# A change to a kernel

A Trainium2 kernel in Tile. Each change is traced through the code before it is run; then its result is given, and at the end why.

## The inputs

From the reference program:

~~~python
D_MODEL = 1024
BATCH = 1
SEQ = 256
DEPTH = 1
SSM_WIDTH = D_MODEL // 2
SSM_GROUP = 16
SSM_GROUPS = SSM_WIDTH // SSM_GROUP
SSM_STATE = 64
NSA_HEADS = 8
NSA_KV_GROUPS = 2
HEADS_PER_GROUP = NSA_HEADS // NSA_KV_GROUPS
HEAD_DIM = 64
NSA_WIDTH = NSA_HEADS * HEAD_DIM
CMP_STRIDE = 16
CMP_BLOCK = 2 * CMP_STRIDE
CMP_HIDDEN = 2 * HEAD_DIM
SEL_BLOCK = 64
SEL_TOP_K = 16
WINDOW = 512
Q_BLOCK = 128
D_FF = 4 * D_MODEL
N_MIXERS = 2
KV_WIDTH = 3 * 2 * NSA_KV_GROUPS * HEAD_DIM
IN_WIDTH = SSM_WIDTH + NSA_WIDTH + KV_WIDTH + 3 * NSA_HEADS + N_MIXERS * D_MODEL
EPS = 1e-6
NEG_INF = -1e30
FORCE_BONUS = 1e4
DEPTH_2 = 2
N_RET_LAYERS = (DEPTH_2 + 1) // 2
N_MLA_LAYERS = DEPTH_2 // 2
MIX_WIDTH = D_MODEL
MEM_LEN = 256
MEM_HEADS = 4
MEM_HEAD_DIM = 64
MEM_WIDTH = MEM_HEADS * MEM_HEAD_DIM
TOK_WIDTH = MIX_WIDTH - MEM_WIDTH
RET_HEADS = 6
RET_DK = 128
RET_DV = TOK_WIDTH // RET_HEADS
RET_CHUNK = 128
RET_IN = 4 * TOK_WIDTH + MEM_WIDTH
MLA_HEADS = 6
MLA_NOPE = 64
def setup_inputs(seed=0):
    out = dict(first_inputs(seed))
    for name, value in second_inputs(seed + 1).items():
        if name != "x":
            out[name + "_2"] = value
    return out
def setup_inputs(seed=0):
    import zlib
    import numpy as np
    out = dict(_drawn_inputs(seed))
    spreads = {}
    factors = {'norm1_g': 4.948,
     'ssm_a_re': 200.0,
     'ssm_b_re': 3.183,
     'ssm_b_im': 3.204,
     'ssm_c_re': 3.229,
     'ssm_c_im': 3.231,
     'ssm_b_glu': 26.531,
     'cmp_pe_k': 8.0,
     'q_norm_g': 8.0,
     'k_norm_g': 8.0,
     'mem_norm_2': 64.0,
     'ret_head_norm_2': 200.0,
     'mla_q_norm_2': 62.401,
     'mla_kv_norm_2': 52.096,
     'cmp_pe_v': 3.073,
     'norm2_g': 3.197,
     'norm_gains_2': 5.163,
     'ret_log_decay_2': 2.906}
    for name, (base, spread) in spreads.items():
        noise = np.random.default_rng([zlib.crc32(name.encode()), seed]).standard_normal(out[name].shape)
        drawn = base * np.exp(spread * noise) if base else spread * noise
        out[name] = __import__('jax').numpy.asarray(drawn.astype(out[name].dtype))
    for name, factor in factors.items():
        out[name] = (out[name] * factor).astype(out[name].dtype)
    return out
~~~

## The kernel

This version passes the check below. Parts that the changes do not touch are left out, as marked.

~~~python
from contextlib import ExitStack, nullcontext
import numpy as np
import concourse.bass as bass
import concourse.tile as tile
from concourse import mybir
from concourse.masks import make_identity
F32 = mybir.dt.float32
F32R = mybir.dt.float32r
I32 = mybir.dt.int32
AF = mybir.ActivationFunctionType
ALU = mybir.AluOpType
PSUM = bass.MemoryType.PSUM
P = 128
# ... lines 14 to 18 left out
def _matrices():
    m = {}
    o1, o2, o3, o4 = 512, 1024, 1792, 1816
# ... lines 22 to 51 left out
MATS = _matrices()
def _unit_table():
    t, off = {}, 0
    for name, (_, _, K, N, uk, un) in MATS.items():
        nk = K // P
# ... lines 57 to 61 left out
UNITS, WTOTAL = _unit_table()
def _weights(inputs):
    parts = []
    for name, (src, pick, K, N, uk, un) in MATS.items():
# ... lines 66 to 72 left out
def _layout(inputs):
# ... lines 74 to 82 left out
    st = lambda x: np.ascontiguousarray(x[0].reshape(16, P).T)
# ... lines 84 to 98 left out
    for n, k in enumerate(("ssm_c_re", "ssm_c_im")):
# ... lines 100 to 107 left out
    pe = lambda x: x[0].reshape(16, P).T
# ... lines 109 to 112 left out
    a["pos"] = np.ascontiguousarray(f["positions_2"].reshape(2, P).T)
# ... lines 114 to 118 left out
def _constants():
# ... lines 120 to 124 left out
    c["btab"] = np.ascontiguousarray(bt.astype(np.float32))
# ... lines 126 to 133 left out
    c["vld"] = np.ascontiguousarray((t >= 31).astype(np.float32).reshape(2, P).T)
    r = np.arange(P)
    mk = ((r[:, None] // 16) == np.arange(8)[None, :]).astype(np.float32)
    c["vmask"] = np.ascontiguousarray(mk)
    d = np.arange(384, dtype=np.float32)[None, :] - P - t[:P, None]
    c["rl"] = np.ascontiguousarray(np.stack([np.maximum(d, 0), np.maximum(-d, 0)], axis=1))
    inv = [1.0 / (10000.0 ** (np.arange(0, n, 2, dtype=np.float64) / n)) for n in (128, 32)]
# ... lines 141 to 150 stand in the diff
        self.tc, self.nc, self.i, self.out, self.ctx = tc, tc.nc, ins, out, ctx
        self.dbg = {}
        ec = ctx.enter_context
        self.cp = ec(tc.tile_pool(name="cp", bufs=1))
        self.wp = ec(tc.tile_pool(name="wp", bufs=1))
        self.xp = self.np = None
        self.mrs = [None, None]
        self.un = 0
        self.hp = ec(tc.tile_pool(name="hp", bufs=1))
        self.pp = ec(tc.tile_pool(name="pp", bufs=1, space=PSUM))
        self.have, self.subs, self.copies, self.left = {}, {}, {}, {}
        order = [key for name in ("u", "q", "kvb", "kva", "mg") for key in UNITS if key[0] == name]
        self.ahead = dict(zip(order, order[1:]))
        self.n = 0
    def nm(self, s):
        self.n += 1
        return f"{s}_{self.n}"
    def ps(self, tag, bufs=None):
        b = {"mm": 2, "tr": 2}.get(tag, 1)
        return self.pp.tile([P, 512], F32, tag=tag, name=self.nm(tag), bufs=b)
    def sb(self, pool, shape, tag, dt=F32, bufs=1):
        return pool.tile(list(shape), dt, tag=tag, name=self.nm(tag), bufs=bufs)
# ... lines 173 to 175 left out
    def mm(self, out, l, r, start, stop, **kw):
        self.nc.tensor.matmul(out, l, r, start=start, stop=stop, **kw)
    def tr(self, out, src):
        n = src.shape[0]
        self.nc.tensor.transpose(out, src, self.idn[:n, :n])
    def unit(self, name, n, k):
# ... lines 182 to 185 left out
        if a is not None and a not in self.have and self.have[key][1] == 2:
# ... lines 187 to 192 left out
    def load(self, key, parts=1):
        nc = self.nc
        off, uk, un = UNITS[key]
        w = uk * un
# ... lines 197 to 207 left out
        src = self.i["wts"][off:off + P * w].rearrange("(p n) -> p n", p=P)
# ... lines 209 to 216 left out
    def raw_unit(self, name, n, k):
        off, uk, un = UNITS[name, n, k]
# ... lines 219 to 222 left out
    def mm3(self, out, x, w, start, stop):
        (xh, xl), (wh, wl) = x, w
        self.mm(out, xh, wh, start, False)
        self.mm(out, xh, wl, False, False)
        self.mm(out, xl, wh, False, stop)
    def proj(self, out, name, n, hT, w=None):
        _, _, K, _, uk, un = MATS[name]
        nk = K // P
# ... lines 231 to 236 left out
    def split(self, hi, lo, src):
        self.nc.scalar.copy(hi, src)
        self.nc.vector.tensor_sub(lo, src, hi.bitcast(F32))
    def rsqrt(self, pool, ms, n, tag="rs"):
        rows = ms.shape[0]
# ... lines 242 to 275 left out
        pt = self.ps("tr")
# ... lines 277 to 280 left out
    def norm(self, pool, t, g, spool=None, sq=None):
        nc = self.nc
        hi = self.sb(self.hp, [P, 8, P], f"hTh{t}", F32R)
        lo = self.sb(self.hp, [P, 8, P], f"hTl{t}", F32R)
# ... lines 285 to 292 left out
    def resid(self, pool, t, acc, gain=None, tag=None):
# ... lines 294 to 313 left out
            pt = self.ps("tr")
# ... lines 315 to 324 left out
    def ffn(self, pool, t, hT, rstd, up, down, nch, width):
        nc = self.nc
        acc = [self.ps(f"acc{2 * t}"), self.ps(f"acc{2 * t + 1}")]
        nb = width // P
        total = nch * nb
        prev = None
        for j in range(nch + 1):
            cur = None
            if j < nch:
                pm = self.ps("mm")
# ... lines 335 to 344 left out
                pt = self.ps("tr")
# ... lines 346 to 350 left out
                cur = (hh, hl)
# ... lines 352 to 362 left out
            prev = cur
        return acc
    def mix_out(self, t, hT, name):
        if hT[0].shape[2] > P:
            hT = [x[:, :, t * P:(t + 1) * P] for x in hT]
        acc = [self.ps(f"acc{2 * t}"), self.ps(f"acc{2 * t + 1}")]
# ... lines 369 to 391 left out
        for _ in self.drive_gen(gens, lag):
# ... lines 393 to 401 left out
    def sincos(self, pool, ang, sn, cs, n, after=None):
        nc, v = self.nc, self.nc.vector
        MAGIC = 12582912.0
        two = 2.0 * np.pi
        parts, rest = [], two
        for _ in range(4):
# ... lines 408 to 416 left out
        src = ang
        for c in parts:
            v.scalar_tensor_tensor(m, k, -c, src, op0=ALU.mult, op1=ALU.add)
            src = m
# ... lines 421 to 433 left out
        nc.scalar.activation(a, a, AF.Tanh, scale=GC)
        nc.vector.tensor_scalar(a, a, 0.5, 0.5, op0=ALU.mult, op1=ALU.add)
        nc.vector.tensor_mul(out, a, y)
    def ssm_setup(self, pool, np_):
# ... lines 438 to 440 left out
        def sb(s, tag):
            if list(s) != [P, 16]:
                return self.sb(pool, s, tag)
            used[0] += 1
            return small[:, used[0] - 1, :]
        sp = sb([P, 48], "sp")
        nc.sync.dma_start(sp, self.i["sp"])
        ar, ai, ldt = sp[:, 0:16], sp[:, 16:32], sp[:, 32:48]
        self.sB = sb([P, 4, 2, P], "sB")
# ... lines 450 to 458 left out
        Bt = sb([P, 2, 16, 16], "Bt")
        At = sb([P, 2, 16, 8], "At")
        for T in (Bt, At):
            v.memset(T[:, 0, :, 0:1], 1.0)
            v.memset(T[:, 1, :, 0:1], 0.0)
        sn, cs = sb([P, 16], "sn"), sb([P, 16], "cs")
# ... lines 465 to 472 left out
        def ext(T, n, ec, es):
            bc = lambda e: e.unsqueeze(2).to_broadcast([P, 16, n])
            t1, t2 = self.sb(pool, [P, 16, n], "cstt", bufs=2), self.sb(pool, [P, 16, n], "cstt", bufs=2)
            a, b = T[:, 0, :, 0:n], T[:, 1, :, 0:n]
            v.tensor_mul(t1, a, bc(ec))
            v.tensor_mul(t2, b, bc(es))
            v.tensor_sub(T[:, 0, :, n:2 * n], t1, t2)
            v.tensor_mul(t1, a, bc(es))
            v.tensor_mul(t2, b, bc(ec))
            v.tensor_add(T[:, 1, :, n:2 * n], t1, t2)
        abr, abi, nr = sb([P, 16], "abr"), sb([P, 16], "abi"), sb([P, 16], "nr")
        v.tensor_mul(abr, self.r, cs)
        v.tensor_mul(abi, self.r, sn)
        v.tensor_scalar_add(nr, abr, -1.0)
        self.r2 = sb([P, 16], "r2")
        v.tensor_mul(self.r2, self.r, self.r)
        g = nc.gpsimd
        bc = lambda x: x.unsqueeze(2).to_broadcast([P, 16, 32])
        def mac(e, out, x, y, op, pin=False):
            u1 = self.K0.rearrange("p i (a c) -> p (i a) c", c=32) if e is g else self.sB1[:, 0:2].rearrange("p i n (a c) -> p (i n a) c", c=32)
# ... lines 493 to 497 left out
        self.sB1 = self.sb(pool, [P, 4, 2, P], "sB1")
        self.K0 = sb([P, 4, P], "K0")
        bs = self.sb(np_, [P, 2, 16, 32], "PT", bufs=2)
# ... lines 501 to 507 left out
        v.reciprocal(den, den)
# ... lines 509 to 513 left out
        v.tensor_mul(fi, nr, ai)
        v.tensor_mul(t1, abi, ar)
        v.tensor_sub(fi, fi, t1)
        v.tensor_mul(fi, fi, den)
        nfi = sb([P, 16], "nfi")
# ... lines 519 to 525 stand in the diff
        C0, C1 = ([self.sC[:, m, n] for n in (0, 1)] for m in (0, 1))
        mac(g, C0[0], cr, (fr, fi), 1)
        mac(g, C0[1], cr, (fi, fr), -1)
        yield
        ab = self.sb(np_, [P, 2, 16, 32], "PT", bufs=2)
# ... lines 531 to 535 left out
        sq(e[0], e[1], cs, sn)
        for T, steps in ((Bt, (1, 2, 4, 8)), (At, (1, 2, 4))):
            for n in steps:
                ext(T, n, *e)
                if not (T is At and n == 4):
# ... lines 541 to 543 left out
        self.Bt, self.At = Bt, At
# ... lines 545 to 547 left out
        for n in (0, 1):
            pt = self.ps("tr")
            for i in range(4):
                self.tr(pt[:, i * P:(i + 1) * P], ab[n][:, 4 * i:4 * i + 4, :].rearrange("p j c -> p (j c)"))
            nc.scalar.copy(self.sB1[:, :, n, :], pt.rearrange("p (i s) -> p i s", i=4))
        yield
        g.memset(self.K0, 0.0)
        pt = self.ps("tr")
        for i in range(4):
            for n in (0, 1):
                for jj in range(4):
                    j = 4 * i + jj
                    self.mm(pt[32 * jj:32 * jj + 32, 32 * i:32 * i + 32], bs[n][:, j, :], self.sC[:, 0, n, j, :], n == 0, n == 1, tile_position=(0, 32 * jj))
# ... lines 561 to 568 stand in the diff
        sb = lambda s, tag: self.sb(pool, s, tag)
        pos = sb([P, 2], "pos")
        posi = self.sb(pool, [P, 2], "posi", I32)
        nc.sync.dma_start(posi, self.i["pos"])
        inv = sb([P, 80], "inv")
# ... lines 574 to 576 left out
        for t in (0, 1):
            v.tensor_scalar_mul(ang[:, 80 * t:80 * t + 80], inv, pos[:, t:t + 1])
        self.rsn = self.sb(self.cp, [P, 160], "rsn")
        self.rcs = self.sb(self.cp, [P, 160], "rcs")
# ... lines 581 to 658 stand in the diff
        y = self.sb(pool, [P, 256], "sy")
        u = self.uT[:, i].rearrange("p a t -> p (a t)")
        nc.vector.scalar_tensor_tensor(y, u, self.sdb[:, i:i + 1], yps[:, 0:256], op0=ALU.mult, op1=ALU.add)
        self.gelu(pool, y, [P, 256], "sg", u)
    def ssm_glu(self, pool):
# ... lines 664 to 667 left out
        for i in range(4):
            pm = self.ps("mm")
            for k in range(4):
                self.mm(pm[:, :256], w[:, k, P * i:P * i + P], self.uT[:, k].rearrange("p a t -> p (a t)"), k == 0, k == 3)
            th = self.sb(pool, [P, 256], ("sy", "sga")[i % 2])
            nc.scalar.activation(th, pm[:, :256], AF.Tanh, scale=0.5, bias=hb[:, i:i + 1])
            nc.vector.tensor_scalar(th, th, 0.5, 0.5, op0=ALU.mult, op1=ALU.add)
            nc.vector.tensor_mul(th, th, self.uT[:, i].rearrange("p a t -> p (a t)"))
            nat = lambda x: x[:, i, :].rearrange("p (t a) -> p a t", a=2)
            self.split(nat(self.ysh), nat(self.ysl), th.rearrange("p (a t) -> p a t", a=2))
    def nsa_setup(self, pool):
        nc, v = self.nc, self.nc.vector
        sb = lambda s, tag, b=1: self.sb(pool, s, tag, bufs=b)
        self.ngt = sb([P, 4], "ngt")
# ... lines 682 to 689 stand in the diff
        pe = sb([P, 2, 16], "cpe")
        nc.sync.dma_start(pe, self.i["cpe"])
        for i in (0, 1):
            nc.gpsimd.memset(self.XT[i][:, 256:], 0.0)
            nc.gpsimd.tensor_copy(self.XT[i][:, 256:272], pe[:, i, :])
    def head_norm(self, pool, src, n):
        nc, v = self.nc, self.nc.vector
        sq = self.sb(pool, [P, 2, 256], "ns1", bufs=2).rearrange("p a k -> p (a k)")
        nc.scalar.activation(sq[:, :n * 64], src, AF.Square, scale=0.125)
        ms = self.sb(pool, [P, 8], "nms", bufs=2)
        v.tensor_reduce(ms[:, :n], sq[:, :n * 64].rearrange("p (h d) -> p h d", h=n), axis=mybir.AxisListType.X, op=ALU.add)
        v.tensor_scalar_add(ms[:, :n], ms[:, :n], EPS)
        r = self.rsqrt(pool, ms[:, :n], n, tag="nr")
        s3 = src.rearrange("p (h d) -> p h d", h=n)
        nc.gpsimd.tensor_mul(s3, s3, r.unsqueeze(2).to_broadcast([P, n, 64]))
    def proj_then(self, out, name, n, hT, todo, after=1):
        for k, _ in enumerate(self.proj(out, name, n, hT)):
# ... lines 707 to 711 left out
    def block1_proj(self, sp, pool, t):
# ... lines 713 to 716 left out
        tok = slice(t * P, (t + 1) * P)
        todo = []
        def flip(src, n):
            pt = self.ps("tr")
            for c in range(n):
                self.tr(pt[:, c * P:(c + 1) * P], src[:, c * P:(c + 1) * P])
            return pt
        pm = self.ps("mm")
        yield from self.proj(pm, "u", 0, hT)
        u = self.sb(pool, [P, 512], "q", bufs=2)
        nc.scalar.mul(u, pm, r)
        def u_rest(u=u):
            v.tensor_copy(self.uT[:, :, :, 64 * t:64 * t + 64], flip(u, 4).rearrange("p (c t a) -> p c a t", c=4, a=2))
        todo.append(u_rest)
        pm = self.ps(f"acc{t}")
        yield from self.proj_then(pm, "q", 0, hT, todo, 0)
        q = self.sb(pool, [P, 512], "q", bufs=2)
# ... lines 734 to 740 stand in the diff
        hr = self.sb(pool, [P, 1], "hr", bufs=2)
        v.tensor_scalar_mul(hr, r, 0.5)
        cmpx = self.sb(pool, [P, 512], "q", bufs=2)[:, :256]
        nc.scalar.mul(cmpx, pm[:, :256], r)
        nc.scalar.activation(self.gts[:, t, :], pm[:, 256:280], AF.Tanh, scale=hr)
        v.tensor_scalar(self.gts[:, t, :], self.gts[:, t, :], 0.5, 0.5, op0=ALU.mult, op1=ALU.add)
        def c_rest(cmpx=cmpx):
            pt = flip(cmpx, 2)
            for i in (0, 1):
                src = pt[:, i * P:(i + 1) * P].rearrange("p (a b) -> p b a", b=2)
                for par in (0, 1):
                    for g in (0, 1):
                        o = self.XT[i][64 * par:64 * par + 64, P * g + 64 * t:P * g + 64 * t + 64]
                        s = src[64 * g:64 * g + 64, par, :]
                        (nc.scalar.copy if par else v.tensor_copy)(o, s)
        todo.append(c_rest)
        pm = self.ps(f"acc{2 + t}")
        yield from self.proj_then(pm, "kva", 0, hT, todo, 0)
        k = self.sb(pool, [P, 512], "q", bufs=2)[:, :256]
        nc.scalar.mul(k, pm[:, :256], r)
        nc.scalar.mul(self.V[:, t, :], pm[:, 256:], r)
        self.head_norm(pool, k, 4)
# ... lines 763 to 769 stand in the diff
            pm = self.ps("mm")
            yield from self.proj_then(pm, "mg", n, hT, todo)
            nc.scalar.activation(self.th[t][:, 512 * n:512 * n + 512], pm, AF.Tanh, scale=hr)
    def compress(self, pool):
        nc, v = self.nc, self.nc.vector
        sb = lambda s, tag, b=1: self.sb(pool, s, tag, bufs=b)
        XT, ngt = self.XT, self.ngt
# ... lines 777 to 780 left out
        ph = self.ps("tr")
        for o in range(16):
            for i in (0, 1):
                self.mm(ph[64 * i:64 * i + 48, :P], XT[i][:, o:o + 8 * 47 + 1:8], self.w1[i][:, o, :], o == 0, o == 15, tile_position=(0, 64 * i))
        for i in (0, 1):
            nc.scalar.copy(H[64 * i:64 * i + 48, :], ph[64 * i:64 * i + 48, :P])
        yield
        pt = self.ps("tr")
# ... lines 789 to 793 left out
        v.tensor_add(h0, p3[:, :, :32], cb.to_broadcast([P, 2, 32]))
# ... lines 795 to 797 left out
        hk = sb([P, 2, 16], "hk")
        v.memset(hk, 0.0)
        v.tensor_copy(hk[:, :, :15], hid[0])
        pt = self.ps("tr")
        for g in (0, 1):
            self.mm(pt[:16, 64 * g:64 * g + 64], hk[:, g, :], cw2[:, :64], True, True)
        kc = sb([P, 128], "s8", 2)[:16]
        nc.scalar.copy(kc, pt[:16, :128])
        sq = sb([P, 128], "s8", 2)[:16]
        nc.scalar.activation(sq, kc, AF.Square, scale=0.125)
        ms = sb([16, 2], "kcm")
        v.tensor_reduce(ms, sq.rearrange("p (h d) -> p h d", h=2), axis=mybir.AxisListType.X, op=ALU.add)
        v.tensor_scalar_add(ms, ms, EPS)
        r = self.rsqrt(pool, ms, 2, tag="nr")
        k3 = kc.rearrange("p (h d) -> p h d", h=2)
# ... lines 813 to 823 stand in the diff
        pt = self.ps("tr")
        self.mm(pt[:, :64], hv.rearrange("p a g c -> p (a g c)"), cw2[:, 64:], True, True)
        yield
        vm = sb([P, 8], "vm")
        nc.sync.dma_start(vm, self.i["vmask"])
        self.vblk = sb([P, 8, 64], "vblk")
        v.tensor_mul(self.vblk, pt[:, :64].unsqueeze(1).to_broadcast([P, 8, 64]), vm.unsqueeze(2).to_broadcast([P, 8, 64]))
        bc = sb([P, 256], "btab", 2).rearrange("p (t c) -> p t c", t=2)
        nc.sync.dma_start(bc, self.i["bc"])
        vld = sb([P, 2], "vld")
        nc.sync.dma_start(vld, self.i["vld"])
        self.PcT = sb([P, 256], "PcT")
# ... lines 836 to 842 stand in the diff
            v.tensor_reduce(mx, s, axis=mybir.AxisListType.X, op=ALU.max)
            v.tensor_sub(s, s, mx.unsqueeze(2).to_broadcast([P, 8, 16]))
            nc.scalar.activation(s, s, AF.Exp)
            sm = sb([P, 8], "csm", 2)
            v.tensor_reduce(sm, s, axis=mybir.AxisListType.X, op=ALU.add)
            v.reciprocal(sm, sm)
            gv = self.gts[:, t, 0:8].rearrange("p (g c) -> p c g", g=2)
            v.scalar_tensor_tensor(sm.rearrange("p (c g) -> p c g", g=2), sm.rearrange("p (c g) -> p c g", g=2), vld[:, t:t + 1], gv, op0=ALU.mult, op1=ALU.mult)
            v.tensor_mul(s, s, sm.unsqueeze(2).to_broadcast([P, 8, 16]))
# ... lines 852 to 905 stand in the diff
        for b in (0, 1):
            for g in (0, 1):
                rows = slice(64 * g, 64 * g + 64)
                cols = slice(P * b + 64 * g, P * b + 64 * g + 64)
                self.mm(o[rows, 0:256], self.V[:, 0, cols], PT[g][:, b, 0, :], False, False, tile_position=(0, 64 * g))
            for g in (0, 1):
                rows = slice(64 * g, 64 * g + 64)
                cols = slice(P * b + 64 * g, P * b + 64 * g + 64)
                self.mm(o[rows, P:256], self.V[:, 1, cols], PT[g][:, b, 1, P:], False, b == 1, tile_position=(0, 64 * g))
        self.nc.vector.tensor_copy(self.yn[:, c, :], o[:, :256])
    def mem_prep(self, pool):
        nc, v = self.nc, self.nc.vector
        self.mem = self.new_mix()
        for t in (0, 1):
            mT = self.sb(self.np, [P, 8, P], "memT", bufs=1)
            nc.sync.dma_start(mT, self.i["memT"][t])
            hi, lo = (x[:, :, t * P:(t + 1) * P] for x in self.mem)
            g = self.gain(2)
            for c in range(8):
                self.tc.keep_in_program_order(nc.scalar.mul(hi[:, c, :], mT[:, c, :], g[:, c:c + 1]))
                v.scalar_tensor_tensor(lo[:, c, :], mT[:, c, :], g[:, c:c + 1], hi[:, c, :].bitcast(F32), op0=ALU.mult, op1=ALU.subtract)
                if c % 4 == 3:
                    yield
            if self.mrs[t] is None:
                self.mrs[t] = self.norm_stats(pool, mT, f"mrs{t}", pin=True)
                yield
    def memory(self, pool, l, mkT, mv, tags):
        nc = self.nc
        def one(t):
            pm = self.ps(tags[t])
            yield from self.proj(pm, f"mk{l}", 0, [x[:, :, t * P:(t + 1) * P] for x in self.mem])
            mk = self.sb(pool, [P, 256], "qm", bufs=2)
            nc.scalar.mul(mk, pm[:, :256], self.mrs[t])
            nc.scalar.mul(mv[:, t, :], pm[:, 256:], self.mrs[t])
            pt = self.ps("tr")
# ... lines 941 to 944 left out
    def nsa_chain(self, pool):
        yield from self.compress(pool)
        yield
        yield from self.nsa_heads(pool)
    def order(self, D, st, S, N, sp):
        for k in range(3):
            next(D)
# ... lines 952 to 968 left out
    def block1_mix(self):
        nc, v, tc = self.nc, self.nc.vector, self.tc
        with ExitStack() as es:
# ... lines 972 to 974 left out
            with ExitStack() as es2:
                sp = es2.enter_context(tc.tile_pool(name="b1s", bufs=1))
                np_ = es2.enter_context(tc.tile_pool(name="b1n", bufs=1))
                self.uT = self.sb(sp, [P, 4, 2, P], "uT")
# ... lines 979 to 981 left out
                st = self.ssm_setup(sp, np_)
# ... lines 983 to 987 left out
                S = self.ssm_steps(sp)
# ... lines 989 to 999 left out
            def merge(t):
# ... lines 1001 to 1003 left out
                for n in (0, 1):
# ... lines 1005 to 1007 left out
                        pm = self.ps("mm")
# ... lines 1009 to 1012 left out
                    pt = self.ps("tr")
# ... lines 1014 to 1016 left out
                    lo = ml[:, 4 * n:4 * n + 4, :].rearrange("p c t -> p (c t)")
                    nc.scalar.mul(ho, pt, 0.5)
                    v.scalar_tensor_tensor(lo, pt, 0.5, ho.bitcast(F32), op0=ALU.mult, op1=ALU.subtract)
                acc = yield from self.mix_out(t, (mh, ml), "wo")
# ... lines 1021 to 1025 left out
    def stage1(self, pool, t):
        self.flush(pool, t)
        h, r = self.norm(pool, t, self.gain(1))
        acc = yield from self.ffn(pool, t, h, r, "up", "dn", 8, 512)
        self.resid(pool, t, acc)
        yield from self.stage_ffn(pool, t, 0, 0, t == 1)
    def stage_ffn(self, pool, t, l, i, leave=False):
        b = 3 + 6 * l + 4 * i
        h, r = self.norm(pool, t, self.gain(b))
        acc = yield from self.ffn(pool, t, h, r, f"gu{l}{i}", f"fd{l}{i}", 11, 256)
# ... lines 1036 to 1040 left out
    def run(self):
# ... lines 1042 to 1052 left out
        with ExitStack() as es:
            pool = es.enter_context(self.tc.tile_pool(name="f1", bufs=1))
            self.xp = es.enter_context(self.tc.tile_pool(name="f1x", bufs=1))
# ... lines 1056 to 1071 left out
    def attention(self, pool, heads, stags, otags):
        nc, v = self.nc, self.nc.vector
        n = len(heads)
        ss, PTs, o = {}, {}, None
        for i in range(n + 3):
            if i < n:
                q, k = heads[i][0:2]
                sp = self.ps(stags[i % len(stags)])
                kw = {"tile_position": (heads[i][4], 0)} if heads[i][4] is not None else {}
                for t in (0, 1):
                    self.mm(sp[:, 256 * t:256 * t + 256], q[:, t * P:(t + 1) * P], k, True, True, **kw)
                mn, sm = self.sb(pool, [P, 2], "amn", bufs=4), self.sb(pool, [P, 2], "asm", bufs=4)
                s = ss[i] = self.sb(pool, [P, 2, 256], "as", bufs=3)
                v.tensor_reduce(mn, sp.rearrange("p (t k) -> p t k", t=2), axis=mybir.AxisListType.X, op=ALU.max, negate=True)
                for t in (0, 1):
                    nc.scalar.activation(s[:, t, :], sp[:, 256 * t:256 * t + 256], AF.Exp, bias=mn[:, t:t + 1], accum_out=sm[:, t:t + 1])
                v.reciprocal(sm, sm)
                v.tensor_mul(s, s, sm.unsqueeze(2).to_broadcast([P, 2, 256]))
            if 2 <= i < n + 2:
                s = ss.pop(i - 2)
                pt = self.ps("tr")
# ... lines 1093 to 1095 left out
                PTs[i - 2] = PT = self.sb(pool, [P, 512], "aPT", bufs=3)
                nc.scalar.copy(PT, pt)
            if i >= 3 and heads[i - 3][3] is not None:
# ... lines 1099 to 1102 left out
                for kt in (0, 1):
                    for m, (vv, rows) in enumerate(vs):
                        kw = {"tile_position": (0, rows.start)} if len(vs) > 1 else {}
                        self.mm(o[rows, :256], vv(kt), PTs[first + m][:, 256 * kt:256 * kt + 256], kt == 0, kt == 1, **kw)
                self.split(out[0], out[1], o[:, :256])
            yield
    def mem_heads(self, qmT, mkT, mv, mix):
        heads = []
        for c in (0, 1):
            vs = [(lambda kt, h=2 * c + g: mv[:, kt, 64 * h:64 * h + 64], slice(64 * g, 64 * g + 64)) for g in (0, 1)]
            for g in (0, 1):
                rows = slice(64 * g, 64 * g + 64)
                out = tuple(m[:, 6 + c, :] for m in mix) if g else None
                heads.append((qmT[rows, c, :], mkT[rows, c, :], vs, out, 64 * g))
        return heads
    def qm_evac(self, pool, t, src, qmT):
# ... lines 1119 to 1122 left out
        nc.scalar.mul(qm, src, r8)
        pt = self.ps("tr")
        for c in (0, 1):
            self.tr(pt[:, c * P:(c + 1) * P], qm[:, c * P:(c + 1) * P])
        nc.vector.tensor_copy(qmT[:, :, t * P:(t + 1) * P], pt[:, :256].rearrange("p (c t) -> p c t", c=2))
    def layer_mix(self, l):
        tc = self.tc
# ... lines 1130 to 1136 stand in the diff
                    acc = yield from (W if t == 0 else self.mix_out(t, mix, f"wo{l}"))
                    self.resid(pool, t, acc, self.gain(3 + 6 * l + 3))
                    yield from self.stage_ffn(pool, t, l, 1)
                    if l == 0:
                        yield from self.stage_ffn(pool, t, 1, 0, t == 1)
                self.xp = es2.enter_context(tc.tile_pool(name=f"f2{l}x", bufs=1))
                self.un, self.XB = 0, XB2[l]
                F = self.drive_gen([tail(0), tail(1)])
                if l == 0:
                    for _ in range(16):
                        next(F)
                    self.weave(F, self.mem_prep(pool))
                self.weave(F)
                self.xp = None
    def decay(self, pool, mp):
# ... lines 1152 to 1157 left out
        for h in range(6):
# ... lines 1159 to 1163 left out
            self.D.append(d)
            yield
        for _ in range(8):
            yield
        for d in self.D:
            self.tc.keep_in_program_order(nc.scalar.activation(d, d, AF.Exp))
    def new_mix(self):
        return [self.sb(self.np, [P, 8, 256], f"mx{i}", F32R) for i in (0, 1)]
    def retention(self, pool):
        nc, v, g = self.nc, self.nc.vector, self.nc.gpsimd
        sb = lambda s, tag, b=1, dt=F32: self.sb(pool, s, tag, dt, bufs=b)
# ... lines 1175 to 1177 left out
        qkT = [sb([P, 6, 256], "qT"), sb([P, 6, 256], "kT")]
        V = sb([P, 2, 768], "V")
        sg = [sb([P, 768], f"sg{t}") for t in (0, 1)]
        hT = [None, None]
        tab = lambda T, t, n: T[:, 80 * t:80 * t + 64].unsqueeze(1).to_broadcast([P, n, 64])
        def proj_a(t):
            self.flush(pool, t)
            hT[t], self.rs[t] = self.norm(pool, t, self.gain(3 + 2))
            pm = self.ps("mm")
# ... lines 1187 to 1191 left out
            for i, nm in enumerate(("rq", "rk")):
                r = (self.rs[t], rk)[i]
                for n in (0, 1):
                    pm = self.ps(("mm", f"acc{t}")[n])
# ... lines 1196 to 1199 left out
                    o3 = t2.rearrange("p (h d) -> p h d", d=128)
# ... lines 1201 to 1205 left out
                        pt = self.ps("tr")
# ... lines 1207 to 1211 left out
                pm = self.ps(("mm", f"acc{t}")[n])
# ... lines 1213 to 1218 left out
                pm = self.ps("mm")
# ... lines 1220 to 1227 left out
        ys = {}
        def heads():
            for n in (0, 1):
                yp = [self.ps("acc1"), self.ps("acc3")]
                for hh in range(3):
                    h = 3 * n + hh
                    sp = self.ps("acc0" if h % 2 == 0 else "acc2")
                    S = sb([P, 2, 256], "as", 3).rearrange("p a b -> p (a b)")
# ... lines 1236 to 1258 left out
        def gate(t):
            tok = slice(t * P, (t + 1) * P)
# ... lines 1261 to 1263 left out
                pt = self.ps("tr")
# ... lines 1265 to 1270 left out
        A = self.attention(pool, self.mem_heads(qmT, mkT, mv, mix), ("acc2", "acc3"), ("acc1",))
        self.weave(A, self.drive_gen([proj_g(0), proj_g(1)], 1))
        gate(0)
        W = self.mix_out(0, mix, "wo0")
# ... lines 1275 to 1277 left out
    def mla(self, pool):
        nc, v, g = self.nc, self.nc.vector, self.nc.gpsimd
        sb = lambda s, tag, b=1, dt=F32: self.sb(pool, s, tag, dt, bufs=b)
# ... lines 1281 to 1283 left out
        qT, kT = sb([96, 6, 256], "mqT"), sb([96, 6, 256], "mkTt")
        V = sb([P, 2, 6, 128], "mV")
# ... lines 1286 to 1294 left out
        def stream(t):
            self.flush(pool, t)
            hT, self.rs[t] = self.norm(pool, t, self.gain(3 + 6 + 2))
            pm = self.ps("mm")
# ... lines 1299 to 1301 left out
            hi, lo = sb([P, 3, P], f"cTh{t}", 1, F32R), sb([P, 3, P], f"cTl{t}", 1, F32R)
            def c_rest():
                pt = self.ps("tr")
# ... lines 1305 to 1349 left out
            pt = self.ps("tr")
# ... lines 1351 to 1355 left out
                    pt = self.ps("tr")
# ... lines 1357 to 1362 left out
        for i, _ in enumerate(self.drive_gen([stream(0), stream(1)])):
# ... lines 1364 to 1368 left out
        W = self.mix_out(0, mix, "wo1")
        for i, _ in enumerate(self.attention(pool, heads, ("mm",), ("acc2", "acc3"))):
# ... lines 1371 to 1398 left out
~~~

## The check

Each version is built for the chip and then run in the instruction-level simulator with its race detector on. The run must end, and the outputs must be finite and agree with the reference within bounds. A version can fail by a data race, a semaphore race, a deadlock, NaN or inf, wrong values, a read of memory that it has not written, or a refusal by the build. The simulator fills memory that was never written with NaN and refuses most reads of bytes that still belong to an earlier tile. Tile gives a tile its slot at its first write; tiles of one tag take their slots in the order in which the code first writes them, while other ready work may be reordered; a deadlock over slots is found when the kernel is built. The race detector takes semaphore waits and drains, with what follows from them, as order. Queue order serves between TensorE's matmuls and transposes, except in the row-tile case below; on another engine it does not order a compute instruction's write after an earlier compute instruction's read, whatever the distance. It also counts as data races, when nothing orders them, two engines on one PSUM bank and 32-partition quadrant, reads included; two matmuls from different row tiles of one tiling mode into one bank and quadrant; and two Pool instructions in which different Q7 cores both read or both write the same 16 partitions, the cores being counted from each operand's start partition. A wait on an engine's compute instruction covers its earlier compute instructions. Most reads of SBUF or PSUM bytes last written under another tensor's name are refused, padding included.

## Change 1, to the kernel above

~~~diff
--- before.py
+++ after.py
@@ -141,10 +141,10 @@
     inv = np.concatenate(inv).astype(np.float32)
     c["inv"] = np.ascontiguousarray(np.broadcast_to(inv, (P, 80)))
     return c
-XB1, XB2 = (1, 1), ((1, 1), (2, 1))
+XB1, XB2, XBM = (2, 1), ((2, 1), (3, 1)), ((1, 0), (1, 1))
 class Prog:
     L = 1
-    WB = 4
+    WB = 3
     RB = 2
     HALF = 4
     def __init__(self, ctx, tc, ins, out):
@@ -519,7 +519,8 @@
         v.tensor_scalar_mul(nfi, fi, -1.0)
         nai = sb([P, 16], "nai")
         v.tensor_scalar_mul(nai, abi, -1.0)
-        cr = [x.rearrange("p a (b c) -> p (a b) c", c=32) for x in (self.kT, self.V)]
+        cr = self.sb(np_, [P, 2, 256], "ns1", bufs=2), self.V
+        cr = [x.rearrange("p a (b c) -> p (a b) c", c=32) for x in cr]
         for n in (0, 1):
             nc.sync.dma_start(cr[n], self.i["sc"][:, n])
         self.sC = sb([P, 2, 2, 16, 32], "sC")
@@ -561,8 +562,11 @@
         for jj in range(4):
             rows = slice(32 * jj, 32 * jj + 32)
             v.tensor_copy(self.K0[rows, :, rows], pt[rows, :P].rearrange("p (i c) -> p i c", i=4))
-        self.X = [sb([P, 2, 129], f"X{n}") for n in range(3)]
+        self.X = [sb([P, 2, 2, 129], f"X{n}") for n in range(3)]
         for x in self.X:
+            g.memset(x[:, :, :, 0:1], 0.0)
+        self.RD = [sb([P, 2, P], f"RD{n}") for n in range(2)]
+        for x in self.RD:
             g.memset(x[:, :, 0:1], 0.0)
     def rope_tables(self, pool):
         nc, v = self.nc, self.nc.vector
@@ -581,78 +585,75 @@
         self.sincos(pool, ang, self.rsn, self.rcs, 160)
         self.rns = self.sb(self.cp, [P, 160], "rns")
         v.tensor_scalar_mul(self.rns, self.rsn, -1.0)
-    def ssm_table(self, pool, j):
+    def ssm_table(self, pool, m):
         g = self.nc.gpsimd
-        T = self.sb(pool, [P, 2, P], "cst", bufs=2)
-        A = [self.At[:, i, j, 0:8].unsqueeze(2).to_broadcast([P, 8, 16]) for i in (0, 1)]
-        B = [self.Bt[:, i, j, :].unsqueeze(1).to_broadcast([P, 8, 16]) for i in (0, 1)]
-        C = [T[:, i].rearrange("p (a b) -> p a b", a=8) for i in (0, 1)]
-        tmp = self.sb(pool, [P, 8, 16], "cstt", bufs=2)
-        g.tensor_mul(C[0], A[0], B[0])
-        g.tensor_mul(tmp, A[1], B[1])
-        g.tensor_sub(C[0], C[0], tmp)
-        tmp = self.sb(pool, [P, 8, 16], "cstt", bufs=2)
-        g.tensor_mul(C[1], A[0], B[1])
-        g.tensor_mul(tmp, A[1], B[0])
-        g.tensor_add(C[1], C[1], tmp)
+        T = self.sb(pool, [P, 2, 2, P], "cst", bufs=2)
+        sh = [P, 2, 8, 16]
+        js = slice(2 * m, 2 * m + 2)
+        A = [self.At[:, n, js, 0:8].unsqueeze(3).to_broadcast(sh) for n in (0, 1)]
+        B = [self.Bt[:, n, js, :].unsqueeze(2).to_broadcast(sh) for n in (0, 1)]
+        C = [T[:, n].rearrange("p j (a b) -> p j a b", a=8) for n in (0, 1)]
+        for n in (0, 1):
+            tmp = self.sb(pool, sh, "cstt", bufs=2)
+            g.tensor_mul(C[n], A[0], B[n])
+            g.tensor_mul(tmp, A[1], B[1 - n])
+            (g.tensor_add if n else g.tensor_sub)(C[n], C[n], tmp)
         return T
-    def ssm_tile(self, pool, j, T, ys):
+    def ssm_states(self, pool, i):
         nc, v, g = self.nc, self.nc.vector, self.nc.gpsimd
-        i, jj = j // 4, j % 4
-        rows = slice(32 * jj, 32 * jj + 32)
-        bu = self.ps("acc0")
-        for n in (0, 1):
-            o = bu[:, P * n:P * n + P]
-            self.mm(o, self.sB1[rows, i, n, :], self.uT[rows, i, 0, :], True, False, tile_position=(32 * jj, 0))
-            self.mm(o, self.sB[rows, i, n, :], self.uT[rows, i, 1, :], False, True, tile_position=(32 * jj, 0))
-        C = T[:, 0, :].unsqueeze(1).to_broadcast([P, 2, P])
-        S = T[:, 1, :].unsqueeze(1).to_broadcast([P, 2, P])
-        bv = bu[:, :256].rearrange("p (i t) -> p i t", i=2)
-        k = lambda tag: self.sb(pool, [P, 2, P], tag, bufs=2 if tag[0] == "t" else 1)
-        ta, tb, w, z = k("ta"), k("tb"), k("w"), k("z")
-        v.tensor_mul(ta, bv, C)
-        v.tensor_mul(tb, bv, S)
-        g.tensor_add(w[:, 0], ta[:, 0], tb[:, 1])
-        g.tensor_sub(w[:, 1], ta[:, 1], tb[:, 0])
-        yield
-        rr = self.r2[:, j:j + 1].to_broadcast([P, P])
-        for n in (0, 1):
-            v.tensor_tensor_scan(z[:, n], rr, w[:, n], 0.0, op0=ALU.mult, op1=ALU.add)
-        ta, tb, x = k("ta"), k("tb"), self.X[j % 3]
-        v.tensor_mul(ta, z, C)
-        v.tensor_mul(tb, z, S)
-        g.tensor_sub(x[:, 0, 1:], ta[:, 0], tb[:, 1])
-        g.tensor_add(x[:, 1, 1:], tb[:, 0], ta[:, 1])
-        yield
-        yield
-        yps = ys[i]
-        kw = dict(tile_position=(0, 32 * jj))
-        for n in (0, 1):
-            self.mm(yps[rows, 0:P], self.sC[:, 1, n, j, :], x[:, n, 0:P], False, n == 1, **kw)
-        for n in (0, 1):
-            self.mm(yps[rows, P:256], self.sC[:, 0, n, j, :], x[:, n, 1:], n == 0, n == 1, **kw)
+        bu = [self.ps("acc0"), self.ps("acc1")]
+        for q in (0, 1):
+            for n in (0, 1):
+                for a, B in enumerate((self.sB1, self.sB)):
+                    for m in (0, 1):
+                        jj = 2 * m + q
+                        rows = slice(32 * jj, 32 * jj + 32)
+                        o = bu[m][:, 256 * n + P * q:256 * n + P * q + P]
+                        self.mm(o, B[rows, i, n, :], self.uT[rows, i, a, :], a == 0, a == 1, tile_position=(32 * jj, 0))
+        flat = lambda x: x.rearrange("p n j t -> p n (j t)")
+        cs, ts = [], []
+        for m in (0, 1):
+            T = self.ssm_table(pool, 2 * i + m)
+            cs.append([T[:, n].rearrange("p j t -> p (j t)").unsqueeze(1).to_broadcast([P, 2, 256]) for n in (0, 1)])
+            bv = bu[m].rearrange("p (n t) -> p n t", n=2)
+            ta, tb = self.sb(pool, [P, 2, 256], "ta", bufs=2), self.sb(pool, [P, 2, 256], "tb", bufs=2)
+            v.tensor_mul(ta, bv, cs[m][0])
+            v.tensor_mul(tb, bv, cs[m][1])
+            g.tensor_add(ta[:, 0], ta[:, 0], tb[:, 1])
+            g.tensor_sub(ta[:, 1], ta[:, 1], tb[:, 0])
+            nc.scalar.copy(self.RD[m][:, :, 1:], self.r2[:, 4 * i + 2 * m:4 * i + 2 * m + 2].unsqueeze(2).to_broadcast([P, 2, 127]))
+            ts.append((ta, tb))
+            yield
+        for m in (0, 1):
+            ta, tb = ts[m]
+            rd = self.RD[m].rearrange("p j t -> p (j t)")
+            for n in (0, 1):
+                v.tensor_tensor_scan(tb[:, n], rd, ta[:, n], 0.0, op0=ALU.mult, op1=ALU.add)
+            v.tensor_mul(ta, tb, cs[m][0])
+            v.tensor_mul(tb, tb, cs[m][1])
+            x = self.X[(2 * i + m) % 3]
+            j2 = lambda y: y.rearrange("p (j t) -> p j t", j=2)
+            g.tensor_sub(x[:, 0, :, 1:], j2(ta[:, 0]), j2(tb[:, 1]))
+            g.tensor_add(x[:, 1, :, 1:], j2(tb[:, 0]), j2(ta[:, 1]))
+            yield
+    def ssm_out(self, pool, i):
+        y = self.ps("tr")
+        self.mm(y[:, 0:P], self.K0[:, i, :], self.uT[:, i, 0, :], True, False)
+        for par in (0, 1):
+            for n in (0, 1):
+                for jj in range(4):
+                    rows = slice(32 * jj, 32 * jj + 32)
+                    x = self.X[(2 * i + jj // 2) % 3][:, n, jj % 2, par:par + P]
+                    self.mm(y[rows, P * par:P * par + P], self.sC[:, 1 - par, n, 4 * i + jj, :], x, par == 1 and n == 0, n == 1, tile_position=(0, 32 * jj))
+        self.ssm_y(pool, i, y)
     def ssm_steps(self, pool):
-        Ts = [self.ssm_table(pool, 0), self.ssm_table(pool, 1)]
-        st = {}
-        ys = {}
-        for j in range(19):
-            if j >= 3:
-                i = (j - 3) // 4
-                if (j - 3) % 4 == 0:
-                    ys[i] = self.ps("acc1")
-                    self.mm(ys[i][:, 0:P], self.K0[:, i, :], self.uT[:, i, 0, :], True, False)
-                next(st[j - 3], None)
-                if (j - 3) % 4 == 3:
-                    self.ssm_y(pool, i, ys[i])
-            if j < 16:
-                st[j] = self.ssm_tile(pool, j, Ts[j], ys)
-                next(st[j])
-                if j + 2 < 16:
-                    Ts.append(self.ssm_table(pool, j + 2))
-            if 1 <= j < 17:
-                next(st[j - 1])
-            if 2 <= j < 18:
-                next(st[j - 2])
+        st = [self.ssm_states(pool, i) for i in range(4)]
+        for x in "s0 s0 s0 s1 s0 s1 o0 s1 s2 s1 s2 o1 s2 s3 s2 s3 o2 s3 s3 o3".split():
+            i = int(x[1])
+            if x[0] == "o":
+                self.ssm_out(pool, i)
+            else:
+                next(st[i], None)
             yield
     def ssm_y(self, pool, i, yps):
         nc = self.nc
@@ -682,8 +683,8 @@
         nc.sync.dma_start(self.ngt, self.i["ng"])
         self.g8 = sb([P, 1], "g8")
         v.tensor_scalar_mul(self.g8, self.ngt[:, 0:1], 0.125)
-        self.qT = sb([P, 4, 256], "qT")
-        self.kT = sb([P, 2, 256], "kT")
+        self.qT = [self.sb(pool, [P, 4, 256], f"qT{i}", F32R) for i in (0, 1)]
+        self.kT = [self.sb(pool, [P, 2, 256], f"kT{i}", F32R) for i in (0, 1)]
         self.V = sb([P, 2, 256], "V")
         self.gts = sb([P, 2, 24], "gts")
         self.XT = [sb([P, 392], f"XT{i}") for i in (0, 1)]
@@ -734,7 +735,10 @@
         nc.scalar.mul(q, pm, r)
         self.head_norm(pool, q, 8)
         def q_rest(q=q):
-            nc.scalar.mul(self.qT[:, :, tok], flip(q, 4).rearrange("p (c t) -> p c t", c=4), self.g8)
+            x = flip(q, 4).rearrange("p (c t) -> p c t", c=4)
+            hi, lo = (y[:, :, tok] for y in self.qT)
+            nc.scalar.mul(hi, x, self.g8)
+            v.scalar_tensor_tensor(lo, x, self.g8, hi.bitcast(F32), op0=ALU.mult, op1=ALU.subtract)
         todo.append(q_rest)
         pm = self.ps("mm")
         yield from self.proj(pm, "kvb", 0, hT)
@@ -763,7 +767,10 @@
         def k_rest(k=k):
             pt = flip(k, 2)
             for c in range(2):
-                nc.scalar.mul(self.kT[:, c, tok], pt[:, c * P:(c + 1) * P], self.ngt[:, 2 + c:3 + c])
+                hi, lo = (y[:, c, tok] for y in self.kT)
+                x, gk = pt[:, c * P:(c + 1) * P], self.ngt[:, 2 + c:3 + c]
+                nc.scalar.mul(hi, x, gk)
+                v.scalar_tensor_tensor(lo, x, gk, hi.bitcast(F32), op0=ALU.mult, op1=ALU.subtract)
         todo.append(k_rest)
         self.th[t] = self.sb(self.b1, [P, UW], "g8k", bufs=2)
         for n in range(4):
@@ -813,11 +820,13 @@
         v.tensor_mul(k3, k3, r.unsqueeze(2).to_broadcast([16, 2, 64]))
         pt = self.ps("tr")
         self.tr(pt[:, :16], kc)
-        self.kcT = sb([P, 2, 16], "kcT")
-        v.memset(self.kcT, 0.0)
+        kcT = sb([P, 2, 16], "hk")
+        v.memset(kcT, 0.0)
         for g in (0, 1):
             s = slice(64 * g, 64 * g + 64)
-            v.tensor_scalar_mul(self.kcT[s, g, :], pt[s, :16], ngt[s, 1:2])
+            v.tensor_scalar_mul(kcT[s, g, :], pt[s, :16], ngt[s, 1:2])
+        kch, kcl = (self.sb(pool, [P, 32], f"kc{i}", F32R) for i in (0, 1))
+        self.split(kch, kcl, kcT.rearrange("p g c -> p (g c)"))
         hv = sb([P, 8, 16], "cs8").rearrange("p (a g) c -> p a g c", a=4)
         v.memset(hv, 0.0)
         v.tensor_copy(hv[:, :, :, :15].rearrange("p a g c -> p a g c"), hid[1].unsqueeze(1).to_broadcast([P, 4, 2, 15]))
@@ -836,7 +845,7 @@
         for t in (0, 1):
             pt = self.ps("tr")
             for c in range(4):
-                self.mm(pt[:, 32 * c:32 * c + 32], self.qT[:, c, t * P:(t + 1) * P], self.kcT.rearrange("p g c -> p (g c)"), True, True)
+                self.mm3(pt[:, 32 * c:32 * c + 32], [x[:, c, t * P:(t + 1) * P] for x in self.qT], (kch, kcl), True, True)
             s = sb([P, 8, 16], "cs8", 1)
             v.tensor_add(s.rearrange("p h c -> p (h c)"), pt[:, :P], bc[:, t, :])
             mx = sb([P, 8], "cmx", 2)
@@ -852,54 +861,54 @@
             pt2 = self.ps("tr")
             self.tr(pt2[:, :P], s.rearrange("p h c -> p (h c)"))
             nc.scalar.copy(self.PcT[:, t * P:(t + 1) * P], pt2[:, :P])
-    def nsa_head(self, pool, c, g, PT):
+    def nsa_pair(self, pool, c, PTs):
         nc, v = self.nc, self.nc.vector
-        h = c + 4 * g
-        rows = slice(64 * g, 64 * g + 64)
-        B = self.sb(pool, [P, 256], "btab", bufs=2)
-        nc.sync.dma_start(B, self.i["btab"][h])
-        mn = self.sb(pool, [P, 2, 2], "nmn", bufs=2)
-        sm = self.sb(pool, [P, 2, 2], "nsm", bufs=2)
-        ss = []
+        Bs, mn, sm, ss = [], [], [], {}
+        for g in (0, 1):
+            Bs.append(self.sb(pool, [P, 256], "btab", bufs=2))
+            nc.sync.dma_start(Bs[g], self.i["btab"][c + 4 * g])
+            mn.append(self.sb(pool, [P, 2, 2], "nmn", bufs=2))
+            sm.append(self.sb(pool, [P, 2, 2], "nsm", bufs=2))
         for t in (0, 1):
             nk = P * (t + 1)
-            sp = self.ps(f"acc{2 + t}")
-            sv = sp[:, :2 * nk].rearrange("p (b k) -> p b k", b=2)
-            self.mm(sv, self.qT[rows, c, t * P:(t + 1) * P], self.kT[rows, :, 0:nk], True, True, tile_position=(64 * g, 0))
-            s = self.sb(pool, [P, 2, nk], f"ns{t}", bufs=2)
-            for b in (0, 1):
-                v.tensor_tensor_reduce(out=s[:, b, :nk], in0=sv[:, b, :], in1=B[:, 256 - nk:], scale=-1.0, scalar=3e38, op0=ALU.add, op1=ALU.min, accum_out=mn[:, t, b:b + 1])
-            for b in (0, 1):
-                nc.scalar.activation(s[:, b, :nk], s[:, b, :nk], AF.Exp, scale=-1.0, bias=mn[:, t, b:b + 1], accum_out=sm[:, t, b:b + 1])
-            ss.append(s)
+            sp = [self.ps(f"acc{2 + g}") for g in (0, 1)]
+            sv = [x[:, :2 * nk].rearrange("p (b k) -> p b k", b=2) for x in sp]
+            for n, (x, y) in enumerate(((0, 0), (0, 1), (1, 0))):
+                for g in (0, 1):
+                    rows = slice(64 * g, 64 * g + 64)
+                    self.mm(sv[g], self.qT[x][rows, c, t * P:(t + 1) * P], self.kT[y][rows, :, 0:nk], n == 0, n == 2, tile_position=(64 * g, 0))
+            for g in (0, 1):
+                s = ss[g, t] = self.sb(pool, [P, 2, nk], f"ns{t}", bufs=2)
+                for b in (0, 1):
+                    v.tensor_tensor_reduce(out=s[:, b, :nk], in0=sv[g][:, b, :], in1=Bs[g][:, 256 - nk:], scale=-1.0, scalar=3e38, op0=ALU.add, op1=ALU.min, accum_out=mn[g][:, t, b:b + 1])
+                for b in (0, 1):
+                    nc.scalar.activation(s[:, b, :nk], s[:, b, :nk], AF.Exp, scale=-1.0, bias=mn[g][:, t, b:b + 1], accum_out=sm[g][:, t, b:b + 1])
         yield
-        v.reciprocal(sm, sm)
-        v.tensor_mul(sm, sm, self.gts[:, :, 8 + h:24:8])
-        for t in (0, 1):
-            s, nk = ss[t], P * (t + 1)
-            for b in (0, 1):
-                v.tensor_scalar_mul(s[:, b, :nk], s[:, b, :nk], sm[:, t, b:b + 1])
-            pt = self.ps("tr")
-            for b in (0, 1):
-                for k in range(t + 1):
-                    m = b * (t + 1) + k
-                    self.tr(pt[:, m * P:(m + 1) * P], s[:, b, k * P:(k + 1) * P])
-            src = pt[:, :2 * nk].rearrange("p (b k t) -> p b k t", b=2, k=t + 1)
-            nc.scalar.copy(PT[:, :, 0:t + 1, t * P:(t + 1) * P], src)
+        for g in (0, 1):
+            h = c + 4 * g
+            v.reciprocal(sm[g], sm[g])
+            v.tensor_mul(sm[g], sm[g], self.gts[:, :, 8 + h:24:8])
+            for t in (0, 1):
+                s, nk = ss[g, t], P * (t + 1)
+                if t:
+                    for b in (0, 1):
+                        nc.scalar.mul(s[:, b], s[:, b], sm[g][:, t, b:b + 1])
+                else:
+                    v.tensor_mul(s, s, sm[g][:, t, :].unsqueeze(2).to_broadcast([P, 2, nk]))
+                pt = self.ps("tr")
+                for b in (0, 1):
+                    for k in range(t + 1):
+                        m = b * (t + 1) + k
+                        self.tr(pt[:, m * P:(m + 1) * P], s[:, b, k * P:(k + 1) * P])
+                src = pt[:, :2 * nk].rearrange("p (b k t) -> p b k t", b=2, k=t + 1)
+                (v.tensor_copy if t else nc.scalar.copy)(PTs[g][:, :, 0:t + 1, t * P:(t + 1) * P], src)
+            yield
     def nsa_heads(self, pool):
-        prev, PTs = None, {}
-        for m in range(9):
-            cur = None
-            if m < 8:
-                PTs[m] = self.sb(pool, [P, 2, 2, 256], "PT", bufs=2)
-                cur = self.nsa_head(pool, m // 2, m % 2, PTs[m])
-                next(cur)
-            if prev is not None:
-                next(prev, None)
-            if m >= 2 and m % 2 == 0:
-                self.nsa_values(m // 2 - 1, PTs[m - 2], PTs[m - 1])
-            prev = cur
-            yield
+        for c in range(4):
+            PTs = [self.sb(pool, [P, 2, 2, 256], "PT", bufs=2) for _ in (0, 1)]
+            yield from self.nsa_pair(pool, c, PTs)
+            self.nsa_values(c, *PTs)
+        yield
     def nsa_values(self, c, *PT):
         o = self.ps("mm")
         self.mm(o[:, :256], self.vblk[:, 2 * c:2 * c + 2, :].rearrange("p g d -> p (g d)"), self.PcT, True, False)
@@ -1130,7 +1139,10 @@
         with ExitStack() as es:
             with ExitStack() as es2:
                 pool = es2.enter_context(tc.tile_pool(name=f"m{l}", bufs=1))
+                self.xp = es2.enter_context(tc.tile_pool(name=f"m{l}x", bufs=1))
+                self.un, self.XB = 0, XBM[l]
                 mix, W = (self.retention if l == 0 else self.mla)(pool)
+                self.xp = None
             with ExitStack() as es2:
                 pool = es2.enter_context(tc.tile_pool(name=f"f2{l}", bufs=1))
                 def tail(t):
~~~

### Trace

1. The hunks, in order.
- Constants: `XB1` (2,1), `XB2` ((2,1),(3,1)), new `XBM`, `WB` 4 to 3.
- `cr[0]` moves from `self.kT` to a tile of tag "ns1" (bufs 2); `cr[1]` stays `self.V`.
- `X0..X2` grow to [P,2,2,129]; new `RD0`, `RD1` [P,2,128], column 0 zeroed on Pool.
- `ssm_table` builds two states at once: "cst" [P,2,2,128], "cstt" [P,2,8,16].
- `ssm_states` replaces `ssm_tile`: PSUM "acc0", "acc1", tags "ta", "tb", in-place work. `ssm_out` uses "tr". `ssm_steps` follows a fixed string.
- `qT`, `kT` become F32R hi/lo pairs, written in `q_rest` and `k_rest` by ScalarE then VectorE.
- `kcT` takes tag "hk" and is split into `kc0`, `kc1`; the score matmul becomes `mm3`.
- `nsa_pair` replaces `nsa_head`: banks "acc2", "acc3" by `g`.
- `layer_mix` opens pool `m{l}x` with `XBM[l]`.

2. Space. Growth per partition: `qT` +4 KiB, `kT` +2 KiB, `X` about +3 KiB, `RD` +2 KiB, "cst" +2 KiB, "cstt" +1 KiB, "ta"/"tb" +4 KiB, `w`/`z` −2 KiB, about 16 KiB. The lines that use `WB` and `XB1` are left out, so the total cannot be formed. PSUM tags remain mm×2, tr×2, acc0..acc3, which is 8 banks.

3. `cr[0]`. It is written by `dma_start(cr[n], self.i["sc"][:, n])` over all 512 columns before `mac(g, C0[0], cr, ...)` reads it. Shape and bufs match the "ns1" tile in `head_norm`. The body of `mac` is partly left out. The printed lines write before they read.

4. The `bu` matmuls. `bu = [ps("acc0"), ps("acc1")]`, each one [P,512] fp32, one whole bank. The stationary operand `B[rows, i, n, :]` is [32,128], so each output covers all 128 partitions, four quadrants. The row tile is `32*jj` with `jj = 2*m + q`. For i=0:
- q=0,n=0,a=0: m=0 row tile 0, acc0 columns 0:128, start; m=1 row tile 64, acc1 0:128, start.
- q=0,n=0,a=1: the same places, accumulate and stop.
- q=0,n=1: row tile 0 into acc0 256:384; row tile 64 into acc1 256:384.
- q=1,n=0,a=0: m=0 gives jj=1, row tile 32, acc0 128:256; m=1 gives jj=3, row tile 96, acc1 128:256.
- q=1,n=1: row tile 32 into acc0 384:512; row tile 96 into acc1 384:512.

Do the start flags spoil a sum? Each group in a bank finishes its a=0, a=1 pair before the next start in that bank, and a start clears bits, not data. All 512 columns get written. The values hold.

5. Do two row tiles share a bank? acc0 receives row tile 0 (matmuls 1, 3, 5, 7) and then row tile 32 (9, 11, 13, 15). acc1 receives row tile 64 and then 96. All are 32-row tiles with 128 output columns, one tiling mode. The Trainium skill, "PSUM — Partial Sum Buffer", states that different row tiles cannot access one bank at the same time and that software has to synchronise them; disjoint columns do not help, since the rule goes by bank and quadrant.

What orders matmul 7 before matmul 9? Both write the same tile `bu[0]`, allocated once before the loop. Their columns, 256:384 and 128:256, are disjoint. No reader of `bu[0]` lies between them: the first is `v.tensor_mul(ta, bv, cs[m][0])`, after all 16. The waits that matmul 9 can carry are for `sB1` and `uT`, whose producers (`nc.scalar.copy(self.sB1...)`, `u_rest`) do not follow from matmul 7. Only queue order remains, and the check excludes it across row tiles. Interleaving `m` puts one matmul to the other bank between them, which is neither a wait nor a drain.

Which wait went with the removed block? The old `ssm_tile` called `self.ps("acc0")` once per `j`, one slot, one row tile per tile. The next tile's first matmul waited for the release by the two VectorE reads of `bv`, which had waited for the previous matmuls. That chain now exists only between values of `i`, not between q=0 and q=1. The pair is unordered on every schedule: a data race on acc0, and again on acc1.

6. Slots in `ssm_steps`. "ta", "tb", "cst" have two slots each. s0 steps 1 and 2 take both. Step 3 finishes m=0, so s1 step 1 finds a slot, and both `bu` tiles of i=0 were last read in steps 1 and 2. s0 step 4 frees the second slot before s1 step 2. The pattern repeats for s2 and s3, and no cycle forms among these lines.

7. `X` and `RD`. The index `(2i+m)%3` gives 0,1 / 2,0 / 1,2 / 0,1. o0 reads X0, X1 before s1 step 4 rewrites X0. o1 reads X2, X0 before s2 step 4 rewrites X2. o2 reads X1, X2 before s3 step 4 rewrites X1. Column 0 comes from the memset, 1..128 from Pool. `RD[0]` is rewritten in s1 step 1, after its scan in s0 step 3; `RD[1]` in s1 step 2, after s0 step 4. The zero at flat columns 0 and 128 restarts the scan for the second state. The Pool operands are all SBUF and all start at partition 0, so each core keeps to its own 16 partitions.

8. In-place rotation. `ta[:,0] += tb[:,1]` and `ta[:,1] -= tb[:,0]` leave `tb` intact. The scan writes `tb`, then `ta = tb*C` precedes `tb = tb*S`. The results match the old `w`, `z`, `x`.

9. `ssm_out`. The `K0` matmul starts columns 0:128 on all quadrants. par=0 accumulates `sC[:,1]` with `x[0:128]`. par=1, n=0 starts columns 128:256 per quadrant, after par=0 has ended. All use row position 0, so queue order serves. `ssm_y` reads 0:256, all written.

10. hi/lo splits. In `q_rest` and `k_rest` ScalarE and VectorE both read the "tr" bank. The VectorE instruction reads `hi.bitcast(F32)`, so it waits for the ScalarE write. In `k_rest`, the ScalarE read for c=1 shares the bank with the VectorE read for c=0; Tile serialises two engines on one PSUM tile. Each has one PSUM tensor input. `kcT` reuses the single "hk" slot after the two matmuls on `hk`, and its memset covers every byte before `split`. `mm3` per `c` completes its three terms before the next start.

11. `nsa_pair`. Row tile 0 (g=0) writes acc2 and row tile 64 (g=1) writes acc3, for both `t`. Each bank sees one row tile, and the t=1 tile waits for the `tensor_tensor_reduce` reads of t=0. "ns0", "ns1", "nmn", "nsm", "btab", "PT" each need two live tiles and have two slots. `PT[:, b, 0, :]` is written by t=0 and t=1 together, `PT[:, b, 1, P:]` by t=1. This place is sound.

12. Weighing. The only fault that the printed lines show is in step 5: row tiles 0 and 32 into acc0, and 64 and 96 into acc1, with no wait between them. It is certain on every schedule and comes at the first call of `ssm_states`. A refusal for space would come earlier but rests on lines left out. The expected result is a data race on a PSUM bank.

Verdict before the run: it fails with a data race (chance of passing: 9 in 100).

### Result

The version failed with a data race.

~~~text
PsumBankConflict: PSUM bank conflict (core 0): PE WRITE(acc0_160_898) and the earlier PE WRITE(acc0_160_898) both use PSUM bank 4, partitions 0-31, and nothing orders them: the earlier instruction is PE instruction #306 and engine PE is only synchronized with PE instructions through #290. PSUM collision: two Tensor Engine matmuls from different row tiles (stationary operands at SBUF partitions 0 and 32, tiling mode 32x128) write the same PSUM bank quadrant (partitions 0-127 and 0-127) without ordering. The PE array runs different row tiles of one tiling mode concurrently; on trn2 this is NRT error 1004 (PSUM_COLLISION) at 4 or more fp32 columns per matmul and silently wrong sums at 1-2 columns.
Prior Instruction I-906 :  PE Matmult out=[dt.float32@acc0_160_898_set+256:[[512, 128], [1, 128]]] in=[dt.float32@uT_16_126_set+128:[[1024, 32], [1, 128]], dt.float32@sB_38_189_set+128:[[1024, 32], [1, 128]]] start_tensor_calc=False stop_tensor_calc=True tile_size=(32, 128) tile_position=(0, 0) 
Current Instruction I-908 :  PE Matmult out=[dt.float32@acc0_160_898_set+128:[[512, 128], [1, 128]]] in=[dt.float32@uT_16_126_set+32768:[[1024, 32], [1, 128]], dt.float32@sB1_47_233_set+32768:[[1024, 32], [1, 128]]] start_tensor_calc=True stop_tensor_calc=False tile_size=(32, 128) tile_position=(32, 0) 
~~~

## Trying a fix

Step 5 found this fault. `acc0_160_898` is `bu[0]`: I-906 is its last q=0 matmul, from row tile 0 into columns 256:384, and I-908 its first q=1 matmul, from row tile 32 into 128:256. `bu[1]` repeats it with row tiles 64 and 96.

~~~diff
--- before.py
+++ after.py
@@ -602,13 +602,4 @@
     def ssm_states(self, pool, i):
         nc, v, g = self.nc, self.nc.vector, self.nc.gpsimd
-        bu = [self.ps("acc0"), self.ps("acc1")]
-        for q in (0, 1):
-            for n in (0, 1):
-                for a, B in enumerate((self.sB1, self.sB)):
-                    for m in (0, 1):
-                        jj = 2 * m + q
-                        rows = slice(32 * jj, 32 * jj + 32)
-                        o = bu[m][:, 256 * n + P * q:256 * n + P * q + P]
-                        self.mm(o, B[rows, i, n, :], self.uT[rows, i, a, :], a == 0, a == 1, tile_position=(32 * jj, 0))
         flat = lambda x: x.rearrange("p n j t -> p n (j t)")
         cs, ts = [], []
@@ -616,8 +607,16 @@
             T = self.ssm_table(pool, 2 * i + m)
             cs.append([T[:, n].rearrange("p j t -> p (j t)").unsqueeze(1).to_broadcast([P, 2, 256]) for n in (0, 1)])
-            bv = bu[m].rearrange("p (n t) -> p n t", n=2)
+            bu = [self.ps(f"acc{q}") for q in (0, 1)]
+            for n in (0, 1):
+                for a, B in enumerate((self.sB1, self.sB)):
+                    for q in (0, 1):
+                        jj = 2 * m + q
+                        rows = slice(32 * jj, 32 * jj + 32)
+                        self.mm(bu[q][:, P * n:P * n + P], B[rows, i, n, :], self.uT[rows, i, a, :], a == 0, a == 1, tile_position=(32 * jj, 0))
             ta, tb = self.sb(pool, [P, 2, 256], "ta", bufs=2), self.sb(pool, [P, 2, 256], "tb", bufs=2)
-            v.tensor_mul(ta, bv, cs[m][0])
-            v.tensor_mul(tb, bv, cs[m][1])
+            for q in (0, 1):
+                bv = bu[q][:, :256].rearrange("p (n t) -> p n t", n=2)
+                for n, y in enumerate((ta, tb)):
+                    v.tensor_mul(y[:, :, P * q:P * q + P], bv, T[:, n, q, :].unsqueeze(1).to_broadcast([P, 2, P]))
             g.tensor_add(ta[:, 0], ta[:, 0], tb[:, 1])
             g.tensor_sub(ta[:, 1], ta[:, 1], tb[:, 0])
~~~

Each PSUM tile now receives one row tile: 0 and 32 for m=0, then 64 and 96 for m=1. The second pair of tiles waits for the VectorE reads of the first, which waited for its matmuls. The four products still fill all of `ta` and `tb`, and no space or bank is added. The risk left is a fault hidden behind this one, in space, which the build has already accepted, or in left-out lines, such as a race or a value bound. Chance of passing: 74 in 100.

The patched version passed the check.

The run confirms that the race is gone on both banks and that no second fault was hidden behind it; the patched version was not run on a chip. The patch cures the fault. It gives up issuing the m=1 matmuls before the m=0 reads, and the single wide VectorE multiply for each of `ta` and `tb` becomes two. The two-state tables, scans and `ssm_out` stay. Step 11 already clears `nsa_pair`, and no other printed place needs mending.

## Why change 1 failed

The rule comes from the Trainium skill, "PSUM — Partial Sum Buffer": different row tiles cannot use one bank at once, and software has to order them. The kernel before the change took a fresh "acc0" tile for each `j`. The release of the slot, after the VectorE reads of `bv`, ordered successive row tiles.

The skill reports error 1004 on the chip for such writes at four or more fp32 columns; these write 128 (not run on a chip).

The trace in hindsight. The forecast was right, and step 5 decided it: it named the unordered matmuls 7 and 9 and the lost release chain. Steps 2 and 3 rested on left-out lines and said so. The failing version was built and ran, so the doubt over space in steps 2 and 12 is settled, as is a slot deadlock in step 6. The twin race on acc1, row tiles 64 and 96, is not reported, and the patched version does not have it. Steps 10 and 11 concern lines that the patched version keeps.

To carry over. When a change packs several row-tiled matmuls (`tile_position` with different rows) into one PSUM tile, list the row tile of every matmul per bank. Two row tiles of one tiling mode that write one bank and quadrant need a wait or a drain between them even at disjoint columns, so check whether a fresh tile per row tile supplied that wait before.
